# A change to a kernel

A Trainium2 kernel in raw Bass. Each change is traced through the code before it is run; then its result is given, and at the end why.

## The inputs

From the reference program:

~~~python
D_MODEL = 1024
BATCH = 1
SEQ = 512
DEPTH = 1
CHUNK = 64
Q_BLOCK = 128
TOKEN_BLOCK = 128
EPS = 1e-6
SB_HEADS = 8
SB_HEAD_DIM = 64
SB_WIDTH = SB_HEADS * SB_HEAD_DIM
MLA_HEADS = 8
MLA_NOPE_DIM = 64
MLA_ROPE_DIM = 32
MLA_QK_DIM = MLA_NOPE_DIM + MLA_ROPE_DIM
MLA_V_DIM = 64
MLA_Q_RANK = 384
MLA_KV_RANK = 256
MLA_WIDTH = MLA_HEADS * MLA_V_DIM
ROPE_THETA = 10000.0
MIX_WIDTH = SB_WIDTH + MLA_WIDTH
IN_SPLITS = (SB_WIDTH, 2 * SB_WIDTH, 3 * SB_WIDTH,
             3 * SB_WIDTH + MLA_Q_RANK,
             3 * SB_WIDTH + MLA_Q_RANK + MLA_KV_RANK)
IN_PROJ_WIDTH = 3 * SB_WIDTH + MLA_Q_RANK + MLA_KV_RANK + MLA_ROPE_DIM
PEER_HEADS = 8
PEER_N_KEYS = 128
PEER_N_EXPERTS = PEER_N_KEYS * PEER_N_KEYS
PEER_KEY_DIM = 256
PEER_HALF_DIM = PEER_KEY_DIM // 2
PEER_TOPK = 16
HEAD_DIM = 64
N_HEADS = D_MODEL // HEAD_DIM
ML_HEADS = N_HEADS // 4
FOX_HEADS = (N_HEADS - ML_HEADS) // 2
MOBA_HEADS = N_HEADS - ML_HEADS - FOX_HEADS
FOX_W = FOX_HEADS * HEAD_DIM
def setup_inputs(seed=0):
    out = dict(first_inputs(seed))
    for name, value in second_inputs(seed + 1).items():
        if name != "x":
            out[name + "_2"] = value
    return out
def setup_inputs(seed=0):
    import zlib
    import numpy as np
    out = dict(_drawn_inputs(seed))
    spreads = {}
    factors = {'attn_norm': 2.718,
     'cq_norm': 5.819,
     'ckv_norm': 3.772,
     'q_norm': 5.11,
     'k_norm': 5.144,
     'sb_out_norm': 5.322,
     'mla_out_norm': 5.332,
     'ffn_norm': 8.0,
     'peer_w_q': 5.248,
     'peer_sub_keys': 5.24,
     'peer_u': 5.77,
     'peer_v': 5.215,
     'b_ada_2': 7.261,
     'norm1_g_2': 8.0,
     'norm2_g_2': 22.819,
     'fox_f_bias_2': 25.389,
     'fox_q_g_2': 23.049,
     'fox_k_g_2': 25.532,
     'ml_conv_b_2': 64.0,
     'ml_i_bias_2': 64.0,
     'ml_f_bias_2': 43.493,
     'ml_h_g_2': 64.0,
     'moba_q_g_2': 24.601,
     'moba_k_g_2': 22.799,
     'ml_conv_w_2': 6.075}
    for name, (base, spread) in spreads.items():
        noise = np.random.default_rng([zlib.crc32(name.encode()), seed]).standard_normal(out[name].shape)
        drawn = base * np.exp(spread * noise) if base else spread * noise
        out[name] = __import__('jax').numpy.asarray(drawn.astype(out[name].dtype))
    for name, factor in factors.items():
        out[name] = (out[name] * factor).astype(out[name].dtype)
    return out
~~~

## The kernel

This version passes the check below. Parts that the changes do not touch are left out, as marked.

~~~python
from contextlib import ExitStack
import math
import numpy as np
import concourse.bass as bass
import concourse.mybir as mybir
F32 = mybir.dt.float32
F32R = mybir.dt.float32r
BF16 = mybir.dt.bfloat16
I32 = mybir.dt.int32
U32 = mybir.dt.uint32
ALU = mybir.AluOpType
ACT = mybir.ActivationFunctionType
AX = mybir.AxisListType.X
ds = bass.ds
P = 128
T = 512
TB = T // P
D = 1024
KD = D // P
EPS = 1e-6
MASKED = -1e30
SB_H, HD = 8, 64
SB_W = SB_H * HD
MLA_H, NOPE, ROPE, MLA_QK, MLA_V = 8, 64, 32, 96, 64
Q_RANK, KV_RANK = 384, 256
# ... lines 26 to 28 left out
PH, PK, PN, PD = 8, 16, 128, 128
# ... lines 30 to 43 left out
def program(nc, a, out):
    with ExitStack() as ctx:
# ... lines 46 to 52 left out
        psum = [ctx.enter_context(nc.psum_tensor(f"bank{i}", [P, 512], F32)) for i in range(2)]
# ... lines 54 to 58 left out
        hT, hT_r = sb_twin("hT", [P, KD, T])
        ident = sb("ident", [P, P])
# ... lines 61 to 69 left out
        cos = sb("cos", [P, TB, ROPE // 2])
        sin = sb("sin", [P, TB, ROPE // 2])
        GQ, GK = 2, 2 + SM_H
# ... lines 73 to 81 left out
        def view(start, *dims, of=None):
            n = math.prod(dims)
            assert start + n <= ARENA, (start, dims)
            ap = arena[:, start:start + n] if of is None else of[:, :]
            if len(dims) == 2:
                ap = ap.rearrange("p (a b) -> p a b", b=dims[1])
            if len(dims) == 3:
                ap = ap.rearrange("p (a b c) -> p a b c", b=dims[1], c=dims[2])
            return ap
# ... lines 91 to 94 left out
        at, place = 0, {}
# ... lines 96 to 118 left out
        def counts_from_zero(sems):
            with nc.Block() as block:
                @block.gpsimd
                def _(pool):
                    for s in sems:
                        pool.sem_clear(s)
        norm_sems = [sem("norm_" + n) for n in ("squared", "mean_ready", "rstd_ready", "normed", "turned", "evacuated")]
# ... lines 126 to 136 left out
                    def _(sync):
                        loads(sync)
                if pool_part:
                    @block.gpsimd
                    def _(pool):
                        pool_part(pool)
# ... lines 143 to 211 left out
        attention_sems = [sem("att_" + n) for n in ("staged", "q_turned", "k_turned", "q_ready", "k_ready", "scores", "half",
                                           "ready_for_exp", "probs_ready", "probs_turned", "turned_out", "summed", "stored")]
        def attention(tag, kind, heads, K, scratch, stage, q_gain, k_gain, v, dst, mask, kbias=None,
                      decay=None, qk_T=None, loads=None):
# ... lines 216 to 239 left out
                    def _(sync):
                        loads(sync)
# ... lines 242 to 529 left out
        R = 6
        GT = 2 * P
        U_RING, V_RING, DIAG, Q_T, SC = 0, R * D, 2 * R * D, 2 * R * D + R * P, 2 * R * D + R * P + 2 * GT
        W_Q = SC + 2 * PH * 2 * PN
        KEYS_T = W_Q + KD * 2 * PD
        TK = KEYS_T + 2 * PH * PN
        PROJ_SB = TK + 1740
        Q_UP = PROJ_SB + TB * 3 * SB_W
        K_FULL = Q_UP + TB * MLA_H * MLA_QK
        V_ALL = K_FULL + TB * MLA_H * MLA_QK
        assert V_ALL + TB * MLA_H * MLA_V <= 37900
        LAT_W = Q_RANK + KV_RANK + ROPE
# ... lines 542 to 545 left out
        proj_sb, proj_lat = view(PROJ_SB, TB, 3 * SB_W), view(SC, TB, LAT_W)
        w_uq, w_ukv = view(W_Q, Q_RANK // P, MLA_H * MLA_QK), view(W_Q + 2304, KV_RANK // P, MLA_H * (NOPE + MLA_V))
        assert W_Q + 2304 + 2048 <= PROJ_SB
        pe_gain_q, pe_gain_k = view(37900, ROPE), view(37932, ROPE)
# ... lines 550 to 558 left out
        up_loaded = sem("up_loaded")
# ... lines 560 to 567 left out
        angles = sem("angles")
# ... lines 569 to 625 left out
            def _(pe):
                pe.wait_ge(const_ready, 1)
                pe.wait_ge(pos_float, 1)
                nc.tensor.transpose(psum[1][:, 0:TB], pos_rows[:, :], ident[0:TB, 0:TB]).then_inc(pos_turned, 1)
                for i in range(2):
                    nc.tensor.transpose(psum[0][0:SM_H, P + 8 + i:P + 9 + i], bias_row[0:1, i, 0:SM_H], ident[0:1, 0:1])
                pe.wait_ge(vec_loaded, 16 * (len(pieces) + len(small_gains)))
                nc.tensor.transpose(psum[0][:, 0:P], vec_rows[:, :], ident[:, :])
                nc.tensor.transpose(psum[0][:, P:P + 8], small_rows[:, :], ident[0:8, 0:8]).then_inc(vec_turned, 1)
# ... lines 635 to 676 left out
            def _(act):
                act.wait_ge(angles, 2)
                nc.scalar.activation(sin[:, :, :].rearrange("p b j -> p (b j)"), ang[:, 3, :], ACT.Sin)
                nc.scalar.activation(cos[:, :, :].rearrange("p b j -> p (b j)"), ang[:, 4, :], ACT.Sin)
                act.wait_ge(vec_ready, 1)
                c0, n = place["c_2"]
                nc.scalar.activation(silu_c[:, :], vec[:, c0:c0 + n], ACT.Silu)
        norm_T("n1_", x, [(0, D)], rows, hT, gain_cols=lambda k: col("attn_norm", k),
               ready=lambda engine, tb: engine.wait_ge(x_loaded[tb], 16), parts=split_h)
        ADA_TILE = 512
        ADA_TILES = 6 * D // ADA_TILE
# ... lines 688 to 691 left out
        ADA_EARLY = 8
        ada_w = [view((Q_UP if t < ADA_EARLY else ADA0) + t % 2 * KD * ADA_TILE, KD, ADA_TILE) for t in range(ADA_TILES)]
        assert ADA0 + 2 * KD * ADA_TILE <= DIAG and Q_UP + 2 * KD * ADA_TILE <= 37900
        ada_loaded, ada_used = [sem("ada_loaded0"), sem("ada_loaded1")], sem("ada_used")
# ... lines 696 to 698 left out
        def load_ada(sync, t):
            if t % ADA_EARLY >= 2:
                sync.wait_ge(ada_used, t - 1)
            sync.dma_start(ada_w[t], w_ada[:, :, t * ADA_TILE:(t + 1) * ADA_TILE]).then_inc(ada_loaded[t % 2], 16)
# ... lines 703 to 713 left out
        def ada_turn(pe, t):
            pe.wait_ge(ada_used, t + 1)
            for c in range(CHUNKS):
                n = t * CHUNKS + c
                ins = nc.tensor.matmul(ada_ps[:, n:n + 1], ada_sum[t % 4][:, c * P:(c + 1) * P], ones[:, 0:1],
                                       start=True, stop=True)
            ins.then_inc(ada_turned, 1)
        in_summed, in_copied, w_in_split = sem("in_summed"), sem("in_copied"), sem("w_in_split")
        with nc.Block() as block:
            @block.sync
            def _(sync):
# ... lines 725 to 732 left out
                sync.dma_start(w_uq, a["w_uq"][0].rearrange("(k p) n -> p k n", p=P)).then_inc(up_loaded, 16)
                sync.dma_start(w_ukv, a["w_ukv"][0].rearrange("(k p) n -> p k n", p=P)).then_inc(up_loaded, 16)
                sync.wait_ge(gain_loaded, 48)
            @block.tensor
            def _(pe):
                for i, (_, n) in enumerate(in_tiles):
                    parts = w_in_hi[i % 2][n], w_in_lo[i % 2][n]
                    pe.wait_ge(w_in_split, i + 1)
                    for tb in range(TB):
                        m = TB * i + tb
                        if m >= 7:
                            pe.wait_ge(in_copied, m - 6)
# ... lines 745 to 752 left out
            def _(act):
                for i, (c0, n) in enumerate(in_tiles):
                    for tb in range(TB):
                        act.wait_ge(in_summed, TB * i + tb + 1)
                        dst = proj_sb[:, tb, c0:c0 + n] if i < 4 else proj_lat[:, tb, c0 - CQ0:c0 - CQ0 + n]
                        nc.scalar.copy(dst, psum[(TB * i + tb) % 7][:, 0:n]).then_inc(in_copied, 1)
            @block.vector
            def _(dve):
                for i, (_, n) in enumerate(in_tiles):
                    dve.wait_ge(w_in_loaded[i % 2], 16 * (i // 2) + 16)
                    if i >= 2:
                        dve.wait_ge(in_summed, TB * (i - 1))
                    split(dve, w_in[i], w_in_hi[i % 2][n], w_in_lo[i % 2][n]).then_inc(w_in_split, 1)
                    for t in (2 * i - 4, 2 * i - 3):
                        if t >= 0:
                            ada_weigh(dve, t)
        latent = view(0, TB, LAT_W)
        q_up, k_full = view(Q_UP, TB, MLA_H * MLA_QK), view(K_FULL, TB, MLA_H * MLA_QK)
# ... lines 771 to 780 stand in the diff
        rms_q, rms_k = view(708, TB * MLA_H), view(740, TB * MLA_H)
        key_rows, keysT = view(1024, 2 * PH, PD), view(KEYS_T, 2 * PH, PN)
        KQ, KKV = Q_RANK // P, KV_RANK // P
        KPE = Q_RANK + KV_RANK
        def load_late_ada(sync):
            for t in range(ADA_EARLY, ADA_EARLY + 2):
                load_ada(sync, t)
        norm_T("n2_", proj_lat, [(0, Q_RANK), (Q_RANK, KV_RANK)], latent, hT, gain_cols=lambda k: col("cq_norm", k),
               loads=load_late_ada)
        up_summed, up_copied = sem("up_summed"), sem("up_copied")
# ... lines 791 to 926 stand in the diff
        def att_places(group, gap, offsets, sb_kT, mla_kT, sb_qT, mla_qT, s_ps, t_ps, o_ps, k_ps, q_ps, scratch, shared):
            p = Att()
            p.group, p.gap, p.offsets = group, gap, offsets
            p.n_max = 2 * P * (group + 1)
# ... lines 931 to 939 left out
        def due(p, slot, stage):
            at = slot - p.offsets[stage]
            u = at // p.gap
            return u + p.group * UNITS if at % p.gap == 0 and 0 <= u < UNITS else None
        def head_due(p, slot, lead):
            at = slot + lead
            n = at // (2 * p.gap)
            return n + p.group * UNITS // 2 if at % (2 * p.gap) == 0 and 0 <= n < UNITS // 2 else None
# ... lines 948 to 951 left out
        def turn_q(p, pe, head):
            kind, h, _, _, _ = head_bufs(p, head)
            K = MLA_QK if kind else HD
# ... lines 955 to 960 stand in the diff
                ins = nc.tensor.transpose(p.q_ps[0:K, i * P:(i + 1) * P], src, ident[:, :])
            ins.then_inc(q_turned, 1)
        def turn_k(p, pe, head):
            kind, h, _, _, _ = head_bufs(p, head)
            K = MLA_QK if kind else HD
# ... lines 966 to 971 stand in the diff
            ins.then_inc(k_turned, 1)
# ... lines 973 to 979 stand in the diff
                                 scale=gains[0:K, 0:1] if kind else float(HD) ** -0.5).then_inc(q_ready, 1)
# ... lines 981 to 987 stand in the diff
                nc.vector.tensor_scalar(kT[0:K, :], p.k_ps[0:K, 0:p.n_max], gains[0:K, 1:2], None,
                                        ALU.mult).then_inc(k_ready, 1)
            else:
                copy(kT[0:K, :], p.k_ps[0:K, 0:p.n_max]).then_inc(k_ready, 1)
# ... lines 992 to 1002 left out
        def log_one_plus(p, act, u):
# ... lines 1004 to 1013 left out
            nc.scalar.activation(o, o, ACT.Ln, bias=1.0).then_inc(logged, 1)
        def before_exp(p, dve, u):
            kind, h, tb, n = unit_of(p, u)
            s = p.s_ps[u % len(p.s_ps)][:, 0:n]
            if kind:
                dve.wait_ge(scored, u + 1)
                after(dve, probs_ready, u - 1)
                nc.vector.tensor_reduce(peak[:, u % 2:u % 2 + 1], s, AX, ALU.max, negate=True).then_inc(ready_for_exp, 1)
# ... lines 1022 to 1031 left out
        def exponents(p, act, u):
# ... lines 1033 to 1035 left out
            if kind:
                after(act, stored, u - 1)
                nc.scalar.activation(p.probs[:, 0:n], p.s_ps[u % len(p.s_ps)][:, 0:n], ACT.Exp, bias=peak[:, u % 2:u % 2 + 1],
                                     accum_out=total[:, u % 2:u % 2 + 1]).then_inc(probs_ready, 1)
            else:
                nc.scalar.activation(p.probs[:, 0:n], p.work1[:, 0:n], ACT.Exp).then_inc(probs_ready, 1)
# ... lines 1042 to 1050 left out
        def copy_probs(p, engine, copy, u):
            kind, h, tb, n = unit_of(p, u)
            engine.wait_ge(turned, u + 1)
            after(engine, summed, u)
            copy(p.probsT[:, 0:n], p.t_ps[:, 0:n]).then_inc(turned_out, 1)
# ... lines 1056 to 1065 left out
        def store_out(p, engine, copy, u):
            kind, h, tb, n = unit_of(p, u)
            engine.wait_ge(summed, u + 1)
            if kind:
                r = recip[:, u % 2:u % 2 + 1]
                nc.vector.reciprocal(r, total[:, u % 2:u % 2 + 1])
                engine.drain()
                nc.vector.tensor_scalar(rows[:, tb, SB_W + h * HD:SB_W + (h + 1) * HD], p.o_ps, r, None,
                                        ALU.mult).then_inc(stored, 1)
# ... lines 1075 to 1093 stand in the diff
                    turn_probs(att_a, pe, u)
                if (u := due(att_a, slot, 0)) is not None:
                    score(att_a, pe, u)
                if (head := head_due(att_a, slot, 3)) is not None:
                    turn_q(att_a, pe, head)
# ... lines 1099 to 1108 stand in the diff
            for slot in A_SLOTS:
                if (u := due(att_a, slot, 7)) is not None:
                    store_out(att_a, dve, nc.vector.tensor_copy, u)
                if (u := due(att_a, slot, 5)) is not None:
# ... lines 1113 to 1118 stand in the diff
        w_q_of = [view(V_RING + Q * KD * 2 * PD, KD, 2 * PD) if Q < EARLY else view(W_Q, KD, 2 * PD) for Q in range(2 * PH)]
        w_q_early = sem("w_q_early")
# ... lines 1121 to 1123 left out
        def query_at(Q, late=False):
            return (3 if late else 0) if Q == 0 else Q + (Q >= EARLY)
        def load_w_q(sync, Q):
            src = w_q_all[:, :, Q % PH * 2 * PD:(Q % PH + 1) * 2 * PD]
            if Q < EARLY:
                sync.dma_start(w_q_of[Q], src).then_inc(w_q_early, 16)
                return
            if Q == EARLY:
                sync.wait_ge(stored, UNITS)
            else:
                sync.wait_ge(q_summed, 2 * query_at(Q - 1) + 2)
            sync.dma_start(w_q_of[Q], src).then_inc(w_q_loaded, 16)
# ... lines 1136 to 1139 left out
                def _(pe):
                    for k in range(KD):
                        pe.wait_ge(split_w, k + 1)
                        for tb in range(TB):
                            for half in range(2):
                                c = slice(half * 512, (half + 1) * 512)
                                ins = product(psum[4 * half + tb][:, :], h_rows(k, tb),
                                              [part[:, order[k], c] for part in w_parts], k == 0, k == KD - 1)
                            if k == KD - 1:
                                ins.then_inc(summed, 1)
# ... lines 1150 to 1163 left out
        def o1_step(pe, g, banks, tb, k, w, at=None):
            at = k if at is None else at
# ... lines 1166 to 1196 left out
        iota16 = view(TK + 1346, PK)
        iota16_i = view(TK + 1362, PK).bitcast(I32)
# ... lines 1199 to 1207 left out
        iota_ready = sem("iota_ready")
# ... lines 1209 to 1297 left out
        SM_QK = 2 * SM_W
        NG = 36
# ... lines 1300 to 1341 left out
        KFOX, KML = FOX_W // P, ML_W // P
# ... lines 1343 to 1976 left out
        def opening_act(act):
            act.wait_ge(stored, UNITS)
            for s, c in enumerate(HALVES):
                nc.scalar.activation(n3_junk[:, 1, c], rows[:, 1, c], ACT.Square,
                                     accum_out=stat[:, s, 1:2]).then_inc(open_squared, 1)
# ... lines 1982 to 1985 left out
            for k in range(KD):
                act.wait_ge(open_turned, k + 1)
                nc.scalar.activation(hT_of[0][:, k, :], psum[4 + k % 3][:, 0:GT], ACT.Copy,
                                     scale=col("sb_out_norm", k)).then_inc(open_copied, 1)
# ... lines 1990 to 2002 left out
            nc.scalar.activation(rows[:, 1, :], x[:, 1, :], ACT.Square, accum_out=stat[:, 0, 1:2]).then_inc(open_squared, 1)
# ... lines 2004 to 2007 left out
        def opening_dve(dve, choose):
# ... lines 2009 to 2026 left out
            def scale(tb):
# ... lines 2028 to 2032 left out
            nc.vector.scalar_tensor_tensor(out=rows[:, 0, :], in0=x[:, 0, :], scalar=1.0, in1=x[:, 0, :], op0=ALU.mult,
                                           op1=ALU.mult, accum_out=stat[:, 0, 0:1])
# ... lines 2035 to 2040 stand in the diff
            mean(1)
            scale(1)
# ... lines 2043 to 2051 stand in the diff
                    sync.dma_start(w_o_b[i], w_o_all[:, k0:k1, :]).then_inc(w_o_b_loaded, 16)
                for Q in range(PH + 1, 2 * PH):
                    load_w_q(sync, Q)
                    if Q == PH + 2:
# ... lines 2056 to 2062 left out
                sync.dma_start(ml_gain_a, a["ml_h_g_2"].to_broadcast([P, ML_W])).then_inc(ml_gain_loaded, 16)
# ... lines 2064 to 2066 left out
                sync.wait_ge(v_used, pe_count(STEPS * PK - R))
                for i in range(2):
# ... lines 2069 to 2076 stand in the diff
                nc.gpsimd.memset(view(Q_UP, 1536)[HD:, :], 0.0).then_inc(pads_zeroed, 1)
                pool.drain()
# ... lines 2079 to 2112 left out
            def _(pe):
# ... lines 2114 to 2150 left out
                def turn_mixed(k):
# ... lines 2152 to 2155 left out
                    for i, tb in enumerate(B_TBS):
                        ins = nc.tensor.transpose(psum[4 + k % 4][:, i * P:(i + 1) * P], rows[:, tb, k * P:(k + 1) * P],
                                                  ident[:, :])
                    ins.then_inc(b_turned, 1)
                def turn_h(k):
# ... lines 2161 to 2163 left out
                    after(pe, b_copied, KD + k - 3)
                    for i, tb in enumerate(B_TBS):
# ... lines 2166 to 2171 stand in the diff
                    for j in range(PK):
                        in_background(i * PK + j - B0)
# ... lines 2174 to 2182 left out
            def _(act):
# ... lines 2184 to 2189 left out
                def spread(s, j):
# ... lines 2191 to 2195 left out
                    nc.scalar.activation(diag[:, m % R, :], ident[:, :], ACT.Copy,
                                         scale=coef[:, s % 2, j:j + 1]).then_inc(diag_ready, 1)
                def in_background(slot):
# ... lines 2199 to 2210 left out
                    if slot in (BE, BE + 1):
                        tb = 2 + slot - BE
                        act.wait_ge(stored, 2 * UNITS)
                        for s, c0 in enumerate((0, SB_W)):
                            nc.scalar.activation(att_b.work0[:, 0:512], rows[:, tb, c0:c0 + 512], ACT.Square,
                                                 accum_out=stat[:, s, tb:tb + 1]).then_inc(b_squared, 1)
                            act.drain()
                    if slot == BE + 2:
# ... lines 2219 to 2221 left out
                        nc.scalar.activation(rstd[:, :, 2:4], stat[:, :, 2:4], ACT.Exp, scale=-0.5).then_inc(b_rstd, 1)
                    if BE + 5 <= slot < BE + 5 + KD:
                        k = slot - BE - 5
                        act.wait_ge(b_turned, k + 1)
                        nc.scalar.activation(hT_of[1][:, k, :], psum[4 + k % 4][:, 0:GT], ACT.Copy,
                                             scale=col("sb_out_norm", k)).then_inc(b_copied, 1)
                    if slot in (N4_0, N4_0 + 1):
                        tb = 2 + slot - N4_0
                        act.wait_ge(o1_added, tb + 1)
                        nc.scalar.activation(rows[:, tb, :], x[:, tb, :], ACT.Square,
                                             accum_out=stat[:, 0, tb:tb + 1]).then_inc(b_squared, 1)
                    if slot == N4_0 + 2:
                        act.wait_ge(b_mean, 3)
                        nc.scalar.activation(stat[:, 0, 2:4], stat[:, 0, 2:4], ACT.Ln)
                        act.drain()
                        nc.scalar.activation(rstd[:, 0, 2:4], stat[:, 0, 2:4], ACT.Exp, scale=-0.5).then_inc(b_rstd, 1)
                    if N4_0 + 5 <= slot < N4_0 + 5 + KD // 2:
                        for k in range(2 * (slot - N4_0 - 5), 2 * (slot - N4_0 - 5) + 2):
# ... lines 2240 to 2245 stand in the diff
                    for j in range(PK):
                        if i % PH == 0 and j == 0 and 1 <= i // PH < TB:
# ... lines 2248 to 2262 left out
                        if i * PK + j == N5_0:
                            act.wait_ge(y_added, 3)
                            nc.scalar.activation(rows[:, 2, :], x[:, 2, :], ACT.Square, accum_out=stat[:, 0, 2:3]).then_inc(b_squared, 1)
# ... lines 2266 to 2269 left out
            def _(dve):
# ... lines 2271 to 2320 left out
                def dot(s, j):
# ... lines 2322 to 2325 left out
                    nc.vector.scalar_tensor_tensor(out=u_ring[:, n % R, :], in0=u_ring[:, n % R, :], scalar=1.0,
                                                   in1=h_ps[:, :], op0=ALU.mult, op1=ALU.mult,
                                                   accum_out=pre[:, s % 2, j:j + 1]).then_inc(u_used, 1)
# ... lines 2329 to 2377 left out
                def choose(s):
                    for c in range(2):
                        choose_half(s, c)
# ... lines 2381 to 2388 stand in the diff
                    s = i + AHEAD
                    for j in range(PK):
# ... lines 2391 to 2440 left out
            def _(sync):
                for i in range(2, S0):
                    load_b(sync, i)
                for h in range(KT_SLOTS):
                    move_row(sync, h)
            @block.gpsimd
            def _(pool):
                nc.gpsimd.memset(gate_of[1].bias, 0.0)
                nc.gpsimd.memset(conv_q_of[1], 0.0).then_inc(conv_padded, 1)
                pool.drain()
                nc.gpsimd.iota(gate_of[1].bias[0:SM_H, :], [[1, T]], base=0, channel_multiplier=0,
                               allow_small_or_imprecise_dtypes=True).then_inc(places_ready, 1)
# ... lines 2453 to 2568 left out
            def _(sync):
                sync.dma_start(w_out_b[0][:, 0:3, :], w_out_all[:, 0:KFOX, :]).then_inc(w_out_loaded, 16)
                sync.dma_start(w_out_b[0][:, 3:6, :], w_out_all[:, KFOX + KML:KD, :]).then_inc(w_out_loaded, 16)
                sync.dma_start(w_out_b[1], w_out_all[:, KFOX:KFOX + KML, :]).then_inc(w_out_loaded, 16)
                sync.dma_start(ml_gain_b, a["ml_h_g_2"].to_broadcast([P, ML_W])).then_inc(ml_gain_loaded, 16)
                for h in range(KT_SLOTS, SM_H):
                    move_row(sync, h)
            @block.gpsimd
            def _(pool):
                nc.gpsimd.memset(qT_b[HD:HD + 1, :, :], 1.0).then_inc(ones_ready, 1)
# ... lines 2579 to 2593 left out
            def _(act):
                for slot in B_SLOTS:
                    if (u := due2(att2_b, slot, 3)) is not None:
                        exponents2(att2_b, act, u)
                    if (u := due2(att2_b, slot, 1)) is not None:
                        exp_decay2(att2_b, act, u)
                    if (h := head2_due(att2_b, slot, 2)) is not None:
                        copy_q2(att2_b, act, h)
# ... lines 2602 to 2661 left out
            def _(sync):
                for odd in range(2):
                    load_gu(sync, 0, odd)
# ... lines 2665 to 2683 left out
            def _(act):
                gate_square(act, 1)
                for k in range(2):
                    o2_copy(act, 1, k)
                gate_rms(act, 1)
                for k in range(2, KD):
                    o2_copy(act, 1, k)
                for tb in range(2):
                    n6_stat(act, tb)
                n6_root(act, 0)
            @block.vector
            def _(dve):
                gate_reduce(dve, 1)
                gate_apply(dve, 1, ml_gain_b)
                split_gu(dve, 0, 0)
                dve.wait_ge(n6_squared, 2)
                n6_means(dve, 0)
                n6_scale(dve, 0)
                for b in range(2):
                    o2_add(dve, 1, b, psum[2 * b:2 * b + 2])
# ... lines 2704 to 2872 left out
~~~

## The check

Each version is built for the chip and then run in the instruction-level simulator with its race detector on. The run must end, and the outputs must be finite and agree with the reference within bounds. A version can fail by a data race, a semaphore race, a deadlock, NaN or inf, wrong values, a read of memory that it has not written, or a refusal by the build. The simulator fills memory that was never written with NaN and refuses most reads of bytes that still belong to an earlier tile. The race detector takes semaphore waits and drains, with what follows from them, as order. Queue order serves between TensorE's matmuls and transposes, except in the row-tile case below; on another engine it does not order a compute instruction's write after an earlier compute instruction's read, whatever the distance. It also counts as data races, when nothing orders them, two engines on one PSUM bank and 32-partition quadrant, reads included; two matmuls from different row tiles of one tiling mode into one bank and quadrant; and two Pool instructions in which different Q7 cores both read or both write the same 16 partitions, the cores being counted from each operand's start partition. A wait on an engine's compute instruction covers its earlier compute instructions. Most reads of SBUF or PSUM bytes last written under another tensor's name are refused, padding included.

## Change 1, to the kernel above

~~~diff
--- before.py
+++ after.py
@@ -771,10 +771,10 @@
         v_all = view(V_ALL, TB, MLA_H * MLA_V)
         hT_flat = hT[:, :, :].rearrange("p k t -> p (k t)")
         rows_flat = rows[:, :, :].rearrange("p b d -> p (b d)")
-        squares_q = hT_flat[:, 0:3072].rearrange("p (n d) -> p n d", d=MLA_QK)
-        q_pe = hT_flat[:, 3072:4096].rearrange("p (n d) -> p n d", d=ROPE)
-        squares_k = rows_flat[:, 0:2048].rearrange("p (n d) -> p n d", d=NOPE)
-        t_pe = rows_flat[:, 2048:4096].rearrange("p (i n) -> p i n", i=4)
+        squares_q = rows_flat[:, 0:3072].rearrange("p (n d) -> p n d", d=MLA_QK)
+        q_pe = rows_flat[:, 3072:4096].rearrange("p (n d) -> p n d", d=ROPE)
+        squares_k = hT_flat[:, 0:2048].rearrange("p (n d) -> p n d", d=NOPE)
+        t_pe = rows_flat[:, 2048:3072].rearrange("p (i n) -> p i n", i=4)
         k_pe, u_pe, pe_rot = view(0, TB, ROPE), view(128, 4, TB * ROPE // 2), view(384, TB, ROPE)
         ss_q, ss_k, ss_pe = view(512, TB * MLA_H), view(544, TB * MLA_H), view(576, TB)
         pe_junk = view(580, TB, ROPE)
@@ -791,136 +791,139 @@
         keys_loaded = sem("keys_loaded")
         up_tiles = [(w_uq[:, :, i * 384:(i + 1) * 384], 384) for i in range(2)]
         up_tiles += [(w_ukv[:, :, i * 512:(i + 1) * 512], 512) for i in range(2)]
-        with nc.Block() as block:
-            @block.sync
-            def _(sync):
-                sync.dma_start(key_rows, a["peer_sub_keys"][0].rearrange("c h n d -> n (c h) d")).then_inc(keys_loaded, 16)
-                for t in range(ADA_EARLY + 2, ADA_TILES):
-                    load_ada(sync, t)
-            @block.vector
-            def _(dve):
-                for t in range(ADA_EARLY, ADA_TILES):
-                    ada_weigh(dve, t)
-            @block.tensor
-            def _(pe):
-                pe.wait_ge(up_loaded, 32)
-                for i, (w, n) in enumerate(up_tiles):
-                    k0, kt = (0, KQ) if i < 2 else (KQ, KKV)
-                    for tb in range(TB):
-                        m = TB * i + tb
-                        if m >= 6:
-                            pe.wait_ge(up_copied, m - 5)
-                        for k in range(kt):
-                            ins = nc.tensor.matmul(psum[m % 6][:, 0:n], hT[:, k0 + k, tb * P:(tb + 1) * P],
-                                                   w[:, k, :], start=(k == 0), stop=(k == kt - 1))
-                        ins.then_inc(up_summed, 1)
-            @block.scalar
-            def _(act):
-                for i, (_, n) in enumerate(up_tiles):
-                    for tb in range(TB):
-                        m = TB * i + tb
-                        act.wait_ge(up_summed, m + 1)
-                        if i < 2:
-                            nc.scalar.copy(q_up[:, tb, i * 384:(i + 1) * 384], psum[m % 6][:, 0:n]).then_inc(up_copied, 1)
-                            continue
-                        h0 = (i - 2) * 4
-                        heads = psum[m % 6][:, :].rearrange("p (h d) -> p h d", d=NOPE + MLA_V)
-                        k_of = k_full[:, tb, :].rearrange("p (h d) -> p h d", d=MLA_QK)
-                        v_of = v_all[:, tb, :].rearrange("p (h d) -> p h d", d=MLA_V)
-                        nc.scalar.copy(k_of[:, h0:h0 + 4, 0:NOPE], heads[:, :, 0:NOPE])
-                        nc.scalar.copy(v_of[:, h0:h0 + 4, :], heads[:, :, NOPE:]).then_inc(up_copied, 1)
+        def up_sync(sync):
+            sync.dma_start(key_rows, a["peer_sub_keys"][0].rearrange("c h n d -> n (c h) d")).then_inc(keys_loaded, 16)
+            for t in range(ADA_EARLY + 2, ADA_TILES):
+                load_ada(sync, t)
+        def up_dve(dve):
+            for t in range(ADA_EARLY, ADA_TILES):
+                ada_weigh(dve, t)
+        def up_pe(pe):
+            pe.wait_ge(up_loaded, 32)
+            for i, (w, n) in enumerate(up_tiles):
+                k0, kt = (0, KQ) if i < 2 else (KQ, KKV)
+                for tb in range(TB):
+                    m = TB * i + tb
+                    if m >= 6:
+                        pe.wait_ge(up_copied, m - 5)
+                    for k in range(kt):
+                        ins = nc.tensor.matmul(psum[m % 6][:, 0:n], hT[:, k0 + k, tb * P:(tb + 1) * P],
+                                               w[:, k, :], start=(k == 0), stop=(k == kt - 1))
+                    ins.then_inc(up_summed, 1)
+            for t in range(ADA_EARLY, ADA_TILES):
+                ada_turn(pe, t)
+        def up_act(act):
+            for i, (_, n) in enumerate(up_tiles):
+                for tb in range(TB):
+                    m = TB * i + tb
+                    act.wait_ge(up_summed, m + 1)
+                    if i < 2:
+                        nc.scalar.copy(q_up[:, tb, i * 384:(i + 1) * 384], psum[m % 6][:, 0:n]).then_inc(up_copied, 1)
+                        continue
+                    if m == 2 * TB:
+                        act.drain()
+                        nc.scalar.activation(squares_q, q_heads, ACT.Square).then_inc(squared, 1)
+                    h0 = (i - 2) * 4
+                    heads = psum[m % 6][:, :].rearrange("p (h d) -> p h d", d=NOPE + MLA_V)
+                    k_of = k_full[:, tb, :].rearrange("p (h d) -> p h d", d=MLA_QK)
+                    v_of = v_all[:, tb, :].rearrange("p (h d) -> p h d", d=MLA_V)
+                    nc.scalar.copy(k_of[:, h0:h0 + 4, 0:NOPE], heads[:, :, 0:NOPE])
+                    nc.scalar.copy(v_of[:, h0:h0 + 4, :], heads[:, :, NOPE:]).then_inc(up_copied, 1)
         squared, rms_mean, rms_ready = sem("squared"), sem("rms_mean"), sem("rms_ready")
         keys_turned = sem("keys_turned")
-        with nc.Block() as block:
-            q_heads = q_up.rearrange("p b (h d) -> p (b h) d", d=MLA_QK)
-            k_heads = k_full.rearrange("p b (h d) -> p (b h) d", d=MLA_QK)
-            HALF = ROPE // 2
-            NH = TB * MLA_H
-            @block.tensor
-            def _(pe):
-                pe.wait_ge(keys_loaded, 16)
-                for g in range(4):
-                    for i in range(4):
-                        ins = nc.tensor.transpose(psum[g][:, i * PN:(i + 1) * PN], key_rows[:, 4 * g + i, :], ident[:, :])
-                    ins.then_inc(keys_turned, 1)
-                for t in range(ADA_EARLY, ADA_TILES):
-                    ada_turn(pe, t)
-            @block.scalar
-            def _(act):
-                act.preload_act_table_set("natural_log_exp_and_others")
-                nc.scalar.activation(squares_q, q_heads, ACT.Square).then_inc(squared, 1)
-                nc.scalar.activation(squares_k, k_heads[:, :, 0:NOPE], ACT.Square)
-                for tb in range(TB):
-                    ins = nc.scalar.activation(pe_junk[:, tb, :], proj_lat[:, tb, KPE:KPE + ROPE], ACT.Square,
-                                               accum_out=ss_pe[:, tb:tb + 1])
-                ins.then_inc(squared, 1)
-                for i, (ss, rms) in enumerate(((ss_q, rms_q), (ss_k, rms_k))):
-                    act.wait_ge(rms_mean, i + 1)
-                    nc.scalar.activation(ss, ss, ACT.Ln)
-                    act.drain()
-                    nc.scalar.activation(rms, ss, ACT.Exp, scale=-0.5).then_inc(rms_ready, 1)
-                for g in range(4):
-                    act.wait_ge(keys_turned, g + 1)
-                    nc.scalar.copy(keysT[:, 4 * g:4 * g + 4, :].rearrange("p a b -> p (a b)"), psum[g][:, :])
-            @block.vector
-            def _(dve):
-                dve.wait_ge(squared, 1)
-                nc.vector.tensor_reduce(ss_q, squares_q, AX, ALU.add)
-                dve.drain()
-                nc.vector.tensor_scalar(ss_q, ss_q, 1.0 / MLA_QK, EPS, ALU.mult, ALU.add).then_inc(rms_mean, 1)
-                dve.wait_ge(squared, 2)
-                nc.vector.tensor_reduce(ss_k, squares_k, AX, ALU.add)
-                dve.drain()
-                by_head = ss_k.rearrange("p (b h) -> p b h", h=MLA_H)
-                nc.vector.tensor_tensor(by_head, by_head, ss_pe.unsqueeze(2).to_broadcast([P, TB, MLA_H]), ALU.add)
-                dve.drain()
-                nc.vector.tensor_scalar(ss_k, ss_k, 1.0 / MLA_QK, EPS, ALU.mult, ALU.add).then_inc(rms_mean, 1)
-                nc.vector.tensor_tensor(q_pe, q_heads[:, :, NOPE:MLA_QK], pe_gain_q.unsqueeze(1).to_broadcast([P, NH, ROPE]),
+        heads_scaled, keys_roped, keys_copied = angles, in_copied, w_in_split
+        q_heads = q_up.rearrange("p b (h d) -> p (b h) d", d=MLA_QK)
+        k_heads = k_full.rearrange("p b (h d) -> p (b h) d", d=MLA_QK)
+        HALF = ROPE // 2
+        GH = 2 * MLA_H
+        def turn_keys(pe, g):
+            pe.wait_ge(keys_loaded, 16)
+            after(pe, keys_copied, g)
+            for i in range(4):
+                ins = nc.tensor.transpose(psum[6][:, i * PN:(i + 1) * PN], key_rows[:, 4 * g + i, :], ident[:, :])
+            ins.then_inc(keys_turned, 1)
+        def copy_keys(act, g):
+            act.wait_ge(keys_turned, g + 1)
+            nc.scalar.copy(keysT[:, 4 * g:4 * g + 4, :].rearrange("p a b -> p (a b)"), psum[6][:, :]).then_inc(keys_copied, 1)
+        def square_k(act):
+            nc.scalar.activation(squares_k, k_heads[:, :, 0:NOPE], ACT.Square)
+            for tb in range(TB):
+                ins = nc.scalar.activation(pe_junk[:, tb, :], proj_lat[:, tb, KPE:KPE + ROPE], ACT.Square,
+                                           accum_out=ss_pe[:, tb:tb + 1])
+            ins.then_inc(squared, 1)
+        def root_heads(act, i):
+            ss, rms = ((ss_q, rms_q), (ss_k, rms_k))[i]
+            act.wait_ge(rms_mean, i + 1)
+            nc.scalar.activation(ss, ss, ACT.Ln)
+            act.drain()
+            nc.scalar.activation(rms, ss, ACT.Exp, scale=-0.5).then_inc(rms_ready, 1)
+        def sum_q(dve):
+            dve.wait_ge(squared, 1)
+            nc.vector.tensor_reduce(ss_q, squares_q, AX, ALU.add)
+            dve.drain()
+            nc.vector.tensor_scalar(ss_q, ss_q, 1.0 / MLA_QK, EPS, ALU.mult, ALU.add).then_inc(rms_mean, 1)
+        def sum_k(dve):
+            dve.wait_ge(squared, 2)
+            nc.vector.tensor_reduce(ss_k, squares_k, AX, ALU.add)
+            dve.drain()
+            by_head = ss_k.rearrange("p (b h) -> p b h", h=MLA_H)
+            nc.vector.tensor_tensor(by_head, by_head, ss_pe.unsqueeze(2).to_broadcast([P, TB, MLA_H]), ALU.add)
+            dve.drain()
+            nc.vector.tensor_scalar(ss_k, ss_k, 1.0 / MLA_QK, EPS, ALU.mult, ALU.add).then_inc(rms_mean, 1)
+        def turn_q_places(dve, g):
+            q, pe_g, b = q_heads[:, g * GH:(g + 1) * GH, :], q_pe[:, g * GH:(g + 1) * GH, :], slice(2 * g, 2 * g + 2)
+            dve.drain()
+            nc.vector.tensor_tensor(pe_g, q[:, :, NOPE:MLA_QK], pe_gain_q.unsqueeze(1).to_broadcast([P, GH, ROPE]), ALU.mult)
+            dve.drain()
+            x1 = pe_g[:, :, 0:HALF].rearrange("p (b h) d -> p b h d", h=MLA_H)
+            x2 = pe_g[:, :, HALF:ROPE].rearrange("p (b h) d -> p b h d", h=MLA_H)
+            c = cos[:, b, :].unsqueeze(2).to_broadcast([P, 2, MLA_H, HALF])
+            s = sin[:, b, :].unsqueeze(2).to_broadcast([P, 2, MLA_H, HALF])
+            t = [t_pe[:, i, :].rearrange("p (b h d) -> p b h d", h=MLA_H, d=HALF) for i in range(4)]
+            for o, u, w in zip(t, (x1, x2, x1, x2), (c, s, s, c)):
+                nc.vector.tensor_tensor(o, u, w, ALU.mult)
+        def add_q_places(dve, g):
+            q = q_heads[:, g * GH:(g + 1) * GH, :]
+            flat = [t_pe[:, i, :].rearrange("p (n d) -> p n d", d=HALF) for i in range(4)]
+            dve.drain()
+            nc.vector.tensor_tensor(q[:, :, NOPE:NOPE + HALF], flat[0], flat[1], ALU.subtract)
+            nc.vector.tensor_tensor(q[:, :, NOPE + HALF:MLA_QK], flat[2], flat[3], ALU.add)
+        def scale_q(dve, g):
+            q = q_heads[:, g * GH:(g + 1) * GH, :]
+            dve.drain()
+            dve.wait_ge(rms_ready, 1)
+            nc.vector.tensor_tensor(q, q, rms_q[:, g * GH:(g + 1) * GH].unsqueeze(2).to_broadcast([P, GH, MLA_QK]), ALU.mult)
+        def scale_k(dve, g):
+            k = k_heads[:, g * GH:(g + 1) * GH, 0:NOPE]
+            dve.wait_ge(rms_ready, 2)
+            nc.vector.tensor_tensor(k, k, rms_k[:, g * GH:(g + 1) * GH].unsqueeze(2).to_broadcast([P, GH, NOPE]), ALU.mult)
+            dve.drain().then_inc(heads_scaled, 1)
+        def rope_k(pool):
+            nc.gpsimd.tensor_tensor(k_pe, proj_lat[:, :, KPE:KPE + ROPE],
+                                    pe_gain_k.unsqueeze(1).to_broadcast([P, TB, ROPE]), ALU.mult)
+            pool.drain()
+            x1, x2 = k_pe[:, :, 0:HALF], k_pe[:, :, HALF:ROPE]
+            t = [u_pe[:, i, :].rearrange("p (b d) -> p b d", d=HALF) for i in range(4)]
+            for o, u, w in zip(t, (x1, x2, x1, x2), (cos, sin, sin, cos)):
+                nc.gpsimd.tensor_tensor(o, u, w[:, :, :], ALU.mult)
+            pool.drain()
+            nc.gpsimd.tensor_tensor(pe_rot[:, :, 0:HALF], t[0], t[1], ALU.subtract)
+            nc.gpsimd.tensor_tensor(pe_rot[:, :, HALF:ROPE], t[2], t[3], ALU.add)
+            pool.drain()
+            pool.wait_ge(rms_ready, 2)
+            for tb in range(TB):
+                heads = k_full[:, tb, :].rearrange("p (h d) -> p h d", d=MLA_QK)
+                nc.gpsimd.tensor_tensor(heads[:, :, NOPE:MLA_QK], pe_rot[:, tb:tb + 1, :].to_broadcast([P, MLA_H, ROPE]),
+                                        rms_k[:, tb * MLA_H:(tb + 1) * MLA_H].unsqueeze(2).to_broadcast([P, MLA_H, ROPE]),
                                         ALU.mult)
-                dve.drain()
-                x1 = q_pe[:, :, 0:HALF].rearrange("p (b h) d -> p b h d", h=MLA_H)
-                x2 = q_pe[:, :, HALF:ROPE].rearrange("p (b h) d -> p b h d", h=MLA_H)
-                c = cos[:, :, :].unsqueeze(2).to_broadcast([P, TB, MLA_H, HALF])
-                s = sin[:, :, :].unsqueeze(2).to_broadcast([P, TB, MLA_H, HALF])
-                t = [t_pe[:, i, :].rearrange("p (b h d) -> p b h d", h=MLA_H, d=HALF) for i in range(4)]
-                for o, u, w in zip(t, (x1, x2, x1, x2), (c, s, s, c)):
-                    nc.vector.tensor_tensor(o, u, w, ALU.mult)
-                dve.drain()
-                flat = [t_pe[:, i, :].rearrange("p (n d) -> p n d", d=HALF) for i in range(4)]
-                nc.vector.tensor_tensor(q_heads[:, :, NOPE:NOPE + HALF], flat[0], flat[1], ALU.subtract)
-                nc.vector.tensor_tensor(q_heads[:, :, NOPE + HALF:MLA_QK], flat[2], flat[3], ALU.add)
-                dve.drain()
-                dve.wait_ge(rms_ready, 1)
-                nc.vector.tensor_tensor(q_heads, q_heads, rms_q.unsqueeze(2).to_broadcast([P, NH, MLA_QK]), ALU.mult)
-                dve.wait_ge(rms_ready, 2)
-                nc.vector.tensor_tensor(k_heads[:, :, 0:NOPE], k_heads[:, :, 0:NOPE],
-                                        rms_k.unsqueeze(2).to_broadcast([P, NH, NOPE]), ALU.mult)
-            @block.gpsimd
-            def _(pool):
-                nc.gpsimd.tensor_tensor(k_pe, proj_lat[:, :, KPE:KPE + ROPE],
-                                        pe_gain_k.unsqueeze(1).to_broadcast([P, TB, ROPE]), ALU.mult)
-                pool.drain()
-                x1, x2 = k_pe[:, :, 0:HALF], k_pe[:, :, HALF:ROPE]
-                t = [u_pe[:, i, :].rearrange("p (b d) -> p b d", d=HALF) for i in range(4)]
-                for o, u, w in zip(t, (x1, x2, x1, x2), (cos, sin, sin, cos)):
-                    nc.gpsimd.tensor_tensor(o, u, w[:, :, :], ALU.mult)
-                pool.drain()
-                nc.gpsimd.tensor_tensor(pe_rot[:, :, 0:HALF], t[0], t[1], ALU.subtract)
-                nc.gpsimd.tensor_tensor(pe_rot[:, :, HALF:ROPE], t[2], t[3], ALU.add)
-                pool.drain()
-                pool.wait_ge(rms_ready, 2)
-                for tb in range(TB):
-                    heads = k_full[:, tb, :].rearrange("p (h d) -> p h d", d=MLA_QK)
-                    nc.gpsimd.tensor_tensor(heads[:, :, NOPE:MLA_QK], pe_rot[:, tb:tb + 1, :].to_broadcast([P, MLA_H, ROPE]),
-                                            rms_k[:, tb * MLA_H:(tb + 1) * MLA_H].unsqueeze(2).to_broadcast([P, MLA_H, ROPE]),
-                                            ALU.mult)
+                pool.drain().then_inc(keys_roped, 1)
         def after(engine, count, n):
             if n > 0:
                 engine.wait_ge(count, n)
         (pads_zeroed, q_turned, k_turned, q_ready, k_ready, scored, logged, ready_for_exp, probs_ready, turned, turned_out,
          summed, stored) = attention_sems
         opening_sems = [vec_zeroed, const_ready, pos_float, pos_turned, vec_turned, vec_ready]
-        counts_from_zero(attention_sems + norm_sems + opening_sems)
+        counts_from_zero(attention_sems + norm_sems + opening_sems + [heads_scaled, keys_roped, keys_copied])
         UNITS = 4 * SB_H
         class Att:
             pass
@@ -955,6 +958,8 @@
             if p.shared:
                 after(pe, stored, 2 * head - 2)
             after(pe, q_ready, head)
+            if kind:
+                pe.wait_ge(heads_scaled, p.group + 1)
             for i in range(2):
                 tb = 2 * p.group + i
                 src = q_up[:, tb, h * K:(h + 1) * K] if kind else proj_sb[:, tb, h * K:(h + 1) * K]
@@ -966,6 +971,9 @@
             after(pe, k_ready, head)
             if p.shared:
                 after(pe, turned_out, 2 * head - 1)
+            if kind:
+                pe.wait_ge(heads_scaled, p.group + 1)
+                pe.wait_ge(keys_roped, 2 * p.group + 2)
             for tb in range(2 * p.group + 2):
                 src = k_full[:, tb, h * K:(h + 1) * K] if kind else proj_sb[:, tb, SB_W + h * K:SB_W + (h + 1) * K]
                 ins = nc.tensor.transpose(p.k_ps[0:K, tb * P:(tb + 1) * P], src, ident[:, :])
@@ -973,7 +981,7 @@
         def copy_q(p, act, head):
             kind, h, n, qT, _ = head_bufs(p, head)
             K = MLA_QK if kind else HD
-            act.wait_ge(pads_zeroed, p.group + 1)
+            act.wait_ge(pads_zeroed, 3 if p.group else kind + 1)
             act.wait_ge(q_turned, head + 1)
             after(act, scored, 2 * (head - n) + 2)
             nc.scalar.activation(qT[0:K, :], p.q_ps[0:K, 0:GT], ACT.Copy,
@@ -981,7 +989,7 @@
         def copy_k(p, engine, copy, head):
             kind, h, n, _, kT = head_bufs(p, head)
             K = MLA_QK if kind else HD
-            engine.wait_ge(pads_zeroed, p.group + 1)
+            engine.wait_ge(pads_zeroed, 3 if p.group else kind + 1)
             engine.wait_ge(k_turned, head + 1)
             after(engine, scored, 2 * (head - n) + 2)
             if kind:
@@ -1075,19 +1083,22 @@
             else:
                 copy(rows[:, tb, h * HD:(h + 1) * HD], p.o_ps).then_inc(stored, 1)
         hT_of = [hT_flat[:, g * KD * GT:(g + 1) * KD * GT].rearrange("p (k t) -> p k t", t=GT) for g in range(2)]
+        a_pads = hT_flat[:, 3072:4096]
         att_a = att_places(0, 2, (0, 1, 2, 3, 4, 5, 6, 7),
-                           [view(W_Q + i * GT, GT) for i in range(2)], [view(W_Q + 512 + i * GT, GT) for i in range(2)],
-                           [view(W_Q + 1024 + i * GT, GT) for i in range(2)], [view(W_Q + 1536 + i * GT, GT) for i in range(2)],
-                           psum[0:2], psum[2], psum[3][:, 0:HD], psum[4], psum[5], hT_flat[:, 2048:4096], False)
+                           [a_pads[:, i * GT:(i + 1) * GT] for i in range(2)], [view(W_Q + i * GT, GT) for i in range(2)],
+                           [a_pads[:, 512 + i * GT:512 + (i + 1) * GT] for i in range(2)], [view(W_Q + 512 + i * GT, GT) for i in range(2)],
+                           psum[0:2], psum[2], psum[3][:, 0:HD], psum[4], psum[5], view(DIAG, 1024), False)
         att_b = att_places(1, 4, (0, 1, 2, 3, 4, 5, 6, 7),
                            [view(Q_UP, 512)], [view(Q_UP + 512, 512)], [view(Q_UP + 1024, GT)], [view(Q_UP + 1280, GT)],
                            psum[4:5], psum[5], psum[7][:, GT:GT + HD], psum[5], psum[7], hT_flat[:, 2048:4096], True)
         w_o_all = a["w_o"][0].rearrange("(k p) n -> p k n", p=P)
-        w_o_a = [view(SC, 4, D), view(0, 4, D)]
+        w_o_a = [view(SC, 4, D), view(2048, 4, D)]
         w_o_loaded = sem("w_o_loaded")
         A_SLOTS = range(-3, 2 * UNITS + 8)
         def att_a_pe(pe):
             for slot in A_SLOTS:
+                if slot in (0, 4, 8, 12):
+                    turn_keys(pe, slot // 4)
                 if (u := due(att_a, slot, 6)) is not None:
                     sum_values(att_a, pe, u)
                 if (u := due(att_a, slot, 4)) is not None:
@@ -1099,10 +1110,16 @@
                     turn_k(att_a, pe, head)
         def att_a_act(act):
             for slot in A_SLOTS:
+                if slot in (1, 5, 9, 13):
+                    copy_keys(act, slot // 4)
                 if (u := due(att_a, slot, 3)) is not None:
                     exponents(att_a, act, u)
                 if (u := due(att_a, slot, 1)) is not None:
                     log_one_plus(att_a, act, u)
+                if slot == 2:
+                    square_k(act)
+                if slot in (3, 7):
+                    root_heads(act, slot // 4)
                 if (head := head_due(att_a, slot, 2)) is not None:
                     copy_q(att_a, act, head)
         def att_a_dve(dve):
@@ -1113,6 +1130,19 @@
                     copy_probs(att_a, dve, nc.vector.tensor_copy, u)
                 if (u := due(att_a, slot, 2)) is not None:
                     before_exp(att_a, dve, u)
+                if slot == 0:
+                    sum_q(dve)
+                if slot == 5:
+                    sum_k(dve)
+                for g, at in ((0, 2), (1, 18)):
+                    if slot == at:
+                        turn_q_places(dve, g)
+                    if slot == at + 1:
+                        add_q_places(dve, g)
+                    if slot == at + 5:
+                        scale_q(dve, g)
+                    if slot == at + 7:
+                        scale_k(dve, g)
                 if (head := head_due(att_a, slot, 2)) is not None:
                     copy_k(att_a, dve, nc.vector.tensor_copy, head)
         EARLY = 3
@@ -2035,6 +2065,8 @@
             dve.drain()
             mean(0)
             scale(0)
+            dve.wait_ge(iota_ready, 1)
+            nc.vector.tensor_copy(iota16, iota16_i)
             choose(0)
             o1_add(dve, psum[0:2], 1)
             dve.wait_ge(open_squared, 2 + 1)
@@ -2043,9 +2075,15 @@
         with nc.Block() as block:
             @block.sync
             def _(sync):
+                up_sync(sync)
+                sync.wait_ge(ada_used, ADA_TILES)
+                for Q in range(EARLY):
+                    load_w_q(sync, Q)
+                sync.wait_ge(keys_turned, 4)
+                sync.wait_ge(keys_roped, 1)
                 for i in range(2):
                     sync.dma_start(w_o_a[i], w_o_all[:, 4 * i:4 * i + 4, :]).then_inc(w_o_loaded, 16)
-                for Q in range(PH + 1):
+                for Q in range(EARLY, PH + 1):
                     load_w_q(sync, Q)
                 sync.wait_ge(stored, 2 * UNITS)
                 for i, (k0, k1) in enumerate(((0, 6), (6, 8))):
@@ -2069,8 +2107,12 @@
                     load_b(sync, i)
             @block.gpsimd
             def _(pool):
-                nc.gpsimd.memset(view(W_Q, 2048)[HD:, :], 0.0).then_inc(pads_zeroed, 1)
+                nc.gpsimd.memset(a_pads[HD:, :], 0.0).then_inc(pads_zeroed, 1)
                 pool.drain()
+                pool.wait_ge(up_summed, len(up_tiles) * TB)
+                nc.gpsimd.memset(view(W_Q, 1024)[HD:, :], 0.0).then_inc(pads_zeroed, 1)
+                pool.drain()
+                rope_k(pool)
                 nc.gpsimd.iota(iota16_i, [[1, PK]], base=0, channel_multiplier=0).then_inc(iota_ready, 1)
                 pool.drain()
                 pool.wait_ge(q_turned, UNITS // 2)
@@ -2166,6 +2208,7 @@
                         ins = nc.tensor.transpose(psum[4 + k % 4][:, i * P:(i + 1) * P], rows[:, tb, k * P:(k + 1) * P],
                                                   ident[:, :])
                     ins.then_inc(b_turned, 1)
+                up_pe(pe)
                 att_a_pe(pe)
                 opening_pe(pe)
                 for i in range(STEPS + 1):
@@ -2240,6 +2283,7 @@
                             act.wait_ge(b_turned, KD + k + 1)
                             nc.scalar.copy(hT_of[1][:, k, :], psum[4 + k % 4][:, 0:GT]).then_inc(b_copied, 1)
                 act.preload_act_table_set("natural_log_exp_and_others")
+                up_act(act)
                 att_a_act(act)
                 opening_act(act)
                 for i in range(STEPS + 1):
@@ -2381,8 +2425,7 @@
                     choose_pairs(s)
                     choose_places(s)
                     choose_experts(s)
-                dve.wait_ge(iota_ready, 1)
-                nc.vector.tensor_copy(iota16, iota16_i)
+                up_dve(dve)
                 att_a_dve(dve)
                 opening_dve(dve, choose)
                 for i in range(STEPS + 1):
~~~

### Trace

1. Hunks, in order.
 - Scratch: `squares_q`, `q_pe` and `t_pe` move to `rows_flat` 0:3072, 3072:4096 and 2048:3072. `squares_k` goes to `hT_flat` 0:2048.
 - Two blocks become helpers (`up_*`, `turn_keys`, `copy_keys`, `sum_*`, `scale_*`, `rope_k`). The keys turn through `psum[6]`. Three old semaphores are renamed and cleared.
 - `turn_q` and `turn_k` wait on `heads_scaled` and `keys_roped` for kind 1. The `pads_zeroed` thresholds become kind + 1, or 3.
 - `att_a`: the sb buffers move to `a_pads` (`hT_flat` 3072:4096), the mla buffers to W_Q..W_Q+1024, the scratch to DIAG. `w_o_a[1]` moves to 2048.
 - The att_a loops gain the helper calls at fixed slots. The iota copy moves before `choose(0)`.
 - Sync, Pool, PE, Act and DVE run `up_*` ahead of attention in one block, with new waits before the weight loads and a second memset.

2. Do the new scratch places overlap something live? `up_pe` reads `hT` chunks 0..4, which is `hT_flat` 0:2560, so the first Pool memset on 3072:4096 is disjoint. `squares_k` overwrites 0:2048 from Act at slot 2, and Act has by then passed `act.wait_ge(up_summed, m + 1)` with m = 15, so all matmuls are done. `t_pe` overlays the last third of `squares_q`. `sum_q` at DVE slot 0 reads it, and `turn_q_places` at slot 2 opens with `dve.drain()`. Group A's stores reach `rows` of tb 0 and 1 only (0:2048), the first at slot 7. These are closed by those waits and drains.

3. Arena sums: SC = 12288 + 768 + 512 = 13568, W_Q = 17664, KEYS_T = 19712. `w_uq` and `w_ukv` cover 17664..22016, so `keysT` and the mla pads overlay them. The Pool memset waits `up_summed` 16, and `copy_keys` follows `up_act` on Act. The DIAG scratch is 12288..13312, four 256-column pieces, ending below `proj_lat` at 13568. Before the diagonal is written, `opening_act` waits `stored` 32, which implies the last read of the probabilities.

4. Loads: `w_o_a[0]` covers 13568..17664 over `proj_lat`. The sync queue waits `keys_roped` 1. That increment follows `rms_ready` 2, which follows `rms_mean` 2, which follows `squared` 2, so both `rope_k` and `square_k` have read it. `w_o_a[1]` at 2048..6144 overlays `key_rows` (1024..3072) and is held by `keys_turned` 4. It starts above `rms_k` (740..772). The first three w_q loads at 6144..12288 wait `ada_used` 12. The printed parts hold.

5. Semaphore reuse: `angles`, `in_copied` and `w_in_split` last counted in earlier blocks and are cleared in `counts_from_zero`, a block of its own. `heads_scaled` then gets two increments from DVE and `keys_roped` four from Pool. `keys_copied` gets four from Act, and `turn_keys(g)` waits for g of them before it rewrites `psum[6]`. Bank 6 is outside the m % 6 banks of the up products. No fault there.

6. Could the kind-1 waits lock up? PE turns head h at slot 4h - 3, and DVE raises `heads_scaled` at slot 9. A kind-1 head before h = 3 would hold PE back from scores that DVE needs first. `head_bufs` and `unit_of` are left out, so the order of kinds is not shown; nothing is concluded.

7. Removed blocks: which orders went with them? Formerly a block end stood between the up copies and attention. Now PE runs `up_pe(pe)` and then `att_a_pe(pe)` directly. Banks of m in `up_pe`: m = 0 bank 0, m = 6 bank 0 waiting `up_copied` 1, m = 10 bank 4, m = 11 bank 5, m = 12..15 banks 0..3. The last wait is at m = 15: `pe.wait_ge(up_copied, m - 5)`, value 10. That covers the Act copies of m = 0..9. The copies of m = 10 from bank 4 and m = 11 from bank 5 are not covered.

8. What does PE write next? `ada_turn` for t = 8..11 waits only `ada_used`, raised by the weighing on the DVE queue, whose body is left out. `up_dve` has no printed wait on the up copies. Then slot -3 of `A_SLOTS`: `turn_keys` is not due, and `due` yields None for negative values. `head_due(att_a, -3, 3)` gives at = 0, n = 0, so `turn_q(0)` and `turn_k(0)` are issued.

9. Does either turn hold a wait on Act? In `turn_q(0)` the flag `p.shared` is False and `after(pe, q_ready, 0)` emits nothing. The write goes to `p.q_ps = psum[5]`, columns 0:256. In `turn_k(0)`, `after(pe, k_ready, 0)` emits nothing, and the write goes to `p.k_ps = psum[4]`, columns 0:256. If head 0 were kind 1, PE would wait `heads_scaled` 1, which depends through `squared` 2 on the whole of `up_act`. DVE raises it only at slot 9, after `before_exp(0)` at slot 2 needs a score of head 0, so that choice could never proceed. In any schedule that runs, head 0 is kind 0 and unguarded.

10. The opposite side: for m = 10 and 11 Act reads `heads` from banks 4 and 5, all 128 partitions, in two `nc.scalar.copy` calls. PE's transposes write the same banks, partitions 0:64 and columns 0:256. The Trainium skill's PSUM page says two engines on one bank and quadrant collide and must be guarded by semaphore. Queue order on PE says nothing about Act. The time spent in m = 12..15 and in the ada turns is no order either. The pair is unordered.

11. Other banks: `score(0)` into bank 0 needs `q_ready`, raised on Act after `up_act`, so the copy of m = 12 precedes it, and m = 13..15 likewise. Bank 6 was last read in an earlier block. Only banks 4 and 5 are exposed.

12. Forecast: the missing wait for `up_copied` 12 before the first turns leaves PE writes and Act reads unordered on banks 5 and 4. The detector should report it whatever the timing, near the start of attention. The unseen head order leaves a lesser possibility of a deadlock.

Verdict before the run: it fails with a data race (chance of passing: 6 in 100).

### Result

The version failed with a data race.

~~~text
PsumBankConflict: PSUM bank conflict (core 0): PE WRITE(bank5) and the earlier Activation READ(bank5) both use PSUM bank 5, partitions 0-31, and nothing orders them: the earlier instruction is Activation instruction #67 and engine PE is only synchronized with Activation instructions through #63.
Prior Instruction I-10053 : ACT TensorCopy out=[dt.float32@arena_set+37324:[[38000, 128], [1, 256]]] in=[dt.float32@bank5_set+64:[[512, 128], [128, 4], [1, 64]]]  update:S[up_copied]++1
Current Instruction I-5733 :  PE Matmult out=[dt.float32@bank5_set:[[512, 64], [1, 128]]] in=[dt.float32@ident_set:[[128, 128], [1, 128]], dt.float32@arena_set+23500:[[38000, 128], [1, 64]]] start_tensor_calc=True stop_tensor_calc=True is_transpose=True tile_size=(128, 64) tile_position=(0, 0) 
~~~

## Trying a fix

Steps 7 to 10 found it: Activation #67 is the second copy of m = 11, #63 that of m = 9, PE's last `up_copied` count. I-5733 is the bank 5 transpose of `turn_q(0)`. PE needs a later `up_copied` count before `att_a_pe`.

~~~diff
--- before.py
+++ after.py
@@ -2210,4 +2210,5 @@
                     ins.then_inc(b_turned, 1)
                 up_pe(pe)
+                pe.wait_ge(up_copied, len(up_tiles) * TB)
                 att_a_pe(pe)
                 opening_pe(pe)
~~~

The count is 4 * 4 = 16, one increment per product, so every up copy precedes the first turn, on bank 4 as well as bank 5. Act reaches 16 from `up_summed` alone, which PE raises before the wait, so no cycle arises. The remaining risk is a second fault that the first hid: the unseen head order against `heads_scaled`, or an overlap in a left-out part. Chance of passing: 84 in 100.

The patched version passed the check.

The run confirms that waiting for 16 `up_copied` increments cures the order on banks 4 and 5, and that no second fault lay behind it in the simulator; the patched version was not run on a chip. Banks 4 and 5 alone need a count of 12, so the first turns give up their overlap with the copies of m = 12..15. The end of `up_pe` would serve as well.

## Why change 1 failed

The rule that decides is the check's, and the Trainium skill's PSUM page gives it too: two engines on one bank and quadrant must be ordered. In the starting kernel the products and copies stood in a block of their own, whose end came before attention. The page describes a hardware error with wrong data, and a late copy could also read overwritten columns. A run on a chip can therefore go wrong, though timing may hide it.

The trace in hindsight. Steps 7 to 10 decided it and hold: the ring's last wait, the bank of m = 11 and the unguarded turn of head 0. Step 1 is loose where it counts Pool among the engines that run `up_*`: Pool has no such helper and runs its memsets and `rope_k`. It is also wrong if read as giving `turn_q` a wait on `keys_roped`, which only `turn_k` has, and `t_pe` does not move: it keeps its start at 2048 of `rows_flat` and shrinks to half.

The message names only bank 5; bank 4 follows from the code, and the added wait covers both. The source at 23500 is `PROJ_SB`, which settles that head 0 is kind 0, as step 9 inferred. The pass of the patched version settles step 6's deadlock doubt for the simulator. Step 11 leaned on the left-out body of `score` for its `q_ready` claim, and step 3's four pieces of scratch on left-out lines of `att_places`. Step 8's ada turns write a bank that the printed lines do not give.

To carry over. When separate blocks are merged, list for each PSUM bank and quadrant the last access by another engine and check that the next access is ordered after it, by a wait, a chain of waits or a block end. A ring's own reuse waits stop short of its last copies: here, with six banks and sixteen products, they reached only the tenth.
